# A change to a kernel

A Trainium2 kernel in Tile. Each change is traced through the code before it is run; then its result is given, and at the end why.

## The inputs

From the reference program:

~~~python
D_MODEL = 1024
BATCH = 1
SEQ = 256
DEPTH = 2
DEC_BATCH = 1
DEC_SEQ = 32
PAST_LEN = 512
CHUNK = 64
N_META = 16
H_RET = 4
DK_RET = D_MODEL // 8
DV_RET = 2 * DK_RET
H_SB = 8
D_SB = D_MODEL // 8
Q_BLOCK = 128
POOL_WINDOWS = (2, 4, 8, 16)
N_POOL_GROUPS = 4
D_POOL = D_MODEL
DG_POOL = D_POOL // N_POOL_GROUPS
POOL_BUF = max(POOL_WINDOWS) - 1
N_BRANCH = 3
D_BRANCH = D_MODEL
D_FF = ((8 * D_MODEL // 3 + 127) // 128) * 128
ROPE_BASE = 10000.0
LN_EPS = 1e-5
ALPHA = (2 * DEPTH) ** 0.25
BETA = (8 * DEPTH) ** -0.25
IN_SPLITS = (H_RET * DK_RET, H_RET * DK_RET, H_RET * DV_RET, H_RET * DV_RET,
             H_SB * D_SB, H_SB * D_SB, H_SB * D_SB, D_POOL, N_BRANCH * D_MODEL)
D_IN = sum(IN_SPLITS)
kernel_name = 'hybrid_retention_stickbreak_pool_stream'
_drawn_inputs = setup_inputs
def setup_inputs(seed: int = 0) -> dict:
    key = jax.random.key(seed)
    ks = jax.random.split(key, 20)
    f32 = jnp.float32
    nrm = lambda k, shape: jax.random.normal(k, shape, f32)
    return {
        'x_prompt': nrm(ks[0], (BATCH, SEQ, D_MODEL)),
        'x_sample': nrm(ks[1], (DEC_BATCH, DEC_SEQ, D_MODEL)),
        'cache_sb_k': nrm(ks[2], (DEPTH, DEC_BATCH, PAST_LEN, H_SB, D_SB)),
        'cache_sb_v': nrm(ks[3], (DEPTH, DEC_BATCH, PAST_LEN, H_SB, D_SB)),
        'state_ret': 0.5 * nrm(ks[4], (DEPTH, DEC_BATCH, H_RET, DK_RET, DV_RET)),
        'state_pool': nrm(ks[5], (DEPTH, DEC_BATCH, POOL_BUF, D_POOL)),
        'meta_tokens': nrm(ks[6], (N_META, D_MODEL)),
        'w_in': nrm(ks[7], (DEPTH, D_MODEL, D_IN)) * D_MODEL ** -0.5,
        'ret_norm_g': 1.0 + 0.1 * nrm(ks[8], (DEPTH, H_RET, DV_RET)),
        'pool_mix_w': nrm(ks[9], (DEPTH, N_POOL_GROUPS, DG_POOL, DG_POOL)) * DG_POOL ** -0.5,
        'pool_scale': 1.0 + 0.1 * nrm(ks[10], (DEPTH, D_POOL)),
        'w_branch': nrm(ks[11], (DEPTH, N_BRANCH, D_BRANCH, D_MODEL)) * (D_BRANCH ** -0.5 * BETA),
        'w_out': nrm(ks[12], (DEPTH, D_MODEL, D_MODEL)) * (D_MODEL ** -0.5 * BETA),
        'ffn1_up': nrm(ks[13], (DEPTH, D_MODEL, 2 * D_FF)) * D_MODEL ** -0.5,
        'ffn1_down': nrm(ks[14], (DEPTH, D_FF, D_MODEL)) * (D_FF ** -0.5 * BETA),
        'ffn2_up': nrm(ks[15], (DEPTH, D_MODEL, 2 * D_FF)) * D_MODEL ** -0.5,
        'ffn2_down': nrm(ks[16], (DEPTH, D_FF, D_MODEL)) * (D_FF ** -0.5 * BETA),
        'ln_g': 1.0 + 0.1 * nrm(ks[17], (DEPTH, 3, D_MODEL)),
        'ln_b': 0.02 * nrm(ks[18], (DEPTH, 3, D_MODEL)),
    }
def setup_inputs(seed=0):
    import zlib
    import numpy as np
    out = dict(_drawn_inputs(seed))
    spreads = {}
    factors = {'cache_sb_k': 7.931,
     'cache_sb_v': 3.026,
     'state_pool': 3.698,
     'ret_norm_g': 6.93,
     'pool_scale': 4.793}
    for name, (base, spread) in spreads.items():
        noise = np.random.default_rng([zlib.crc32(name.encode()), seed]).standard_normal(out[name].shape)
        drawn = base * np.exp(spread * noise) if base else spread * noise
        out[name] = jnp.asarray(drawn.astype(out[name].dtype))
    for name, factor in factors.items():
        out[name] = (out[name] * factor).astype(out[name].dtype)
    return out
~~~

## The kernel

This version passes the check below. Parts that the changes do not touch are left out, as marked.

~~~python
import math
from contextlib import ExitStack
import numpy as np
import concourse.bass as bass
import concourse.tile as tile
from concourse import mybir
from concourse._compat import with_exitstack
F32 = mybir.dt.float32
F32R = mybir.dt.float32r
AF = mybir.ActivationFunctionType
ALU = mybir.AluOpType
D = 1024
KD = 8
SEQ = 256
DEPTH = 2
SMP = 32
PAST = 512
META = 16
MP = META + SEQ
T = MP + SMP
HR = 4
DV = 256
HS = 8
POOLB = 15
DFF = 2816
KF = DFF // 128
EPS = 1e-5
ALPHA = (2 * DEPTH) ** 0.25
EPS_S = EPS / (ALPHA * ALPHA)
SCALE = 128.0 ** -0.5
TW = T + 2
UCHUNKS = 16
TPD = 8
NRAW = 5
AHEAD = 3
TPB = 8
NT_T = 16
LN_SET, SIG_SET = "natural_log_exp_and_others", "sigmoid_and_others"
NT_W = 7
def weight_tiles(l):
    out = []
    def chunk(name, pre, ks, n):
        for k in ks:
            out.append((name, pre, k, n))
# ... lines 45 to 73 left out
        chunk("ffn2_up", (l,), range(KD), KF + j)
    for n in range(KD):
        chunk("ffn2_down", (l,), range(KF), n)
    return out
POOL_GROUPS = (3, 2, 1, 0)
POOL_ORDER = tuple(2 * g + i for g in POOL_GROUPS for i in range(2))
def tables():
    t = {}
    t["ident"] = np.eye(128, dtype=np.float32)
    t["ones"] = np.stack([np.full((128, 128), v, np.float32) for v in (1.0 / 256, 1.0 / 1024)], 1)
    i = np.arange(128)
    low = (i[None, :] < i[:, None]).astype(np.float32)
    t["low"] = low
    d1 = np.zeros((128, 416), np.float32)
    d1[:, 16:144] = 1 - low
    d1[:, 288:416] = 1 - low
    t["d1p"] = d1
    r = np.arange(128) % 32
    c = np.arange(32)
    vn = (c[None, :] < r[:, None]).astype(np.float32)
    cm = np.arange(16)
    vm = ((cm[None, :] < r[:, None]) & (r[:, None] < 16)).astype(np.float32)
    vis = np.concatenate([vn, vm], 1)
    t["vis"] = vis
    d1s = np.zeros((128, 560), np.float32)
    d1s[:, 512:] = 1 - vis
    t["d1s"] = d1s
    half = 64
    inv = np.float32(10000.0) ** (-np.arange(half, dtype=np.float32) / np.float32(half))
    pos = np.concatenate([np.arange(MP), META + PAST + np.arange(SMP)]).astype(np.float32)
    ang = (inv[:, None].astype(np.float32) * pos[None, :]).astype(np.float32)
    cos = np.cos(ang).astype(np.float32)
    sin = np.sin(ang).astype(np.float32)
    cos2 = np.concatenate([cos, cos], 0)
    sin2 = np.concatenate([sin, -sin], 0)
    t["rot"] = np.stack([cos2, sin2], 1)
    lg = np.log1p(-np.exp(np.linspace(math.log(1.0 / 32), math.log(1.0 / 512), HR)))
    dec = np.zeros((128, HR, MP), np.float32)
    decc = np.zeros((128, HR, 48), np.float32)
    qsc = np.zeros((128, HR, SMP), np.float32)
    ksc = np.zeros((128, HR, 4), np.float32)
    m = np.arange(128)
    for h in range(HR):
        dl = np.arange(MP)[None, :] - m[:, None]
        dec[:, h] = np.where(dl >= 0, np.exp(lg[h] * np.maximum(dl, 0)), 0)
        dc = np.arange(48)[None, :] - np.arange(48)[:, None]
        same = (np.arange(48)[None, :] < 16) == (np.arange(48)[:, None] < 16)
        decc[:48, h] = np.where((dc >= 0) & same, np.exp(lg[h] * np.maximum(dc, 0)), 0)
        qsc[:, h] = np.exp(lg[h] * (np.arange(SMP) + 1.0))[None, :]
        ksc[:, h, 0] = np.exp(lg[h] * (MP - 1.0 - m))
        ksc[:, h, 1] = np.exp(lg[h] * (MP - 1.0 - 128 - m))
        ksc[:16, h, 2] = np.exp(lg[h] * (15.0 - np.arange(16)))
        ksc[16:48, h, 3] = np.exp(lg[h] * (31.0 - np.arange(32)))
    t["dec"], t["decc"], t["qsc"], t["ksc"] = dec, decc, qsc, ksc
    corr = np.ones((128, 4, 16), np.float32)
    for g in range(4):
        w = 2 ** (g + 1)
        corr[:, g] = (w / np.minimum(np.arange(16) + 1, w))[None, :]
    t["corr"] = corr
    t["eps"] = np.stack([np.full(128, EPS_S), np.full(128, EPS)], 1).astype(np.float32)
    return t, [float(np.exp(lg[h] * 32.0)) for h in range(HR)]
TABLES, GAMMA32 = tables()
TAB_OFF = {}
_o = 0
for _k, _v in TABLES.items():
    TAB_OFF[_k] = (_o, _v.shape[1:])
    _o += int(np.prod(_v.shape[1:]))
TAB_W = _o
VEC_RG, VEC_PS = 96, 112
VEC_W = 128
@with_exitstack
def trunk(ctx, tc, xT, wts, kc_d, vc_d, s0_d, sp_d, vec_d, tab_d, y_d, kv_d, ret_d, pool_d):
    nc = tc.nc
    PSUM = bass.MemoryType.PSUM
    const = ctx.enter_context(tc.tile_pool(name="const", bufs=1))
    quad = ctx.enter_context(tc.tile_pool(name="quad", bufs=21))
    wraw = ctx.enter_context(tc.tile_pool(name="wraw", bufs=NRAW))
    whl = ctx.enter_context(tc.tile_pool(name="whl", bufs=4))
    tmp = ctx.enter_context(tc.tile_pool(name="tmp", bufs=2))
    psd = ctx.enter_context(tc.tile_pool(name="psd", bufs=3, space=PSUM))
    psa = ctx.enter_context(tc.tile_pool(name="psa", bufs=5, space=PSUM))
    V, A, G, PE, SP = nc.vector, nc.scalar, nc.gpsimd, nc.tensor, nc.sync
    def newquad(name, dt=F32):
        return quad.tile([128, 4, TW], dt, tag="q", name=name)
    def pair(name):
        return [newquad(f"{name}{i}") for i in range(2)]
    def pair_r(name):
        return ([newquad(f"{name}h{i}", F32R) for i in range(2)],
                [newquad(f"{name}l{i}", F32R) for i in range(2)])
    def t304(name):
        return tmp.tile([128, T], F32, tag="t", name=name, bufs=NT_T)
    def t560(name):
        return tmp.tile([128, 560], F32, tag="w", name=name, bufs=NT_W)
    def pa():
        return psa.tile([128, 512], F32, tag="a", name="pa")
    def tt(e, out, a, b, op):
        e.tensor_tensor(out=out, in0=a, in1=b, op=op)
    def stt(e, out, a, s, b, op0, op1):
        e.scalar_tensor_tensor(out=out, in0=a, scalar=s, in1=b, op0=op0, op1=op1)
    def act(out, in_, f=AF.Copy, **kw):
        A.activation(out, in_, f, **kw)
    tab = const.tile([128, TAB_W], F32, name="tab")
    vec = const.tile([128, VEC_W], F32, name="vec")
    def TB(k):
        o, s = TAB_OFF[k]
        ap = tab[:, o:o + int(np.prod(s))]
        if len(s) == 2:
            ap = ap.rearrange("p (a b) -> p a b", a=s[0])
        return ap
    ident = TB("ident")
    ntiles = wts.shape[0] * TPD
    raws, his, los = {}, {}, {}
    state = {"raw": 0, "blk": 0, "pos": 0}
    def fetch(i, parts=1):
        if i < wts.shape[0]:
            r = wraw.tile([128, TPD * 128], F32, tag="raw", name="raw")
            w = TPD * 128 // parts
            for j in range(parts):
                SP.dma_start(out=r[:, j * w:j * w + w], in_=wts[i, :, j * w:j * w + w])
            raws[i] = r
    def prep_hi(b, parts=1):
        if b * TPB < ntiles:
            hi = whl.tile([128, TPB * 128], F32R, tag="hi", name="whi", bufs=AHEAD + 2)
            act(hi, raws[b])
            his[b] = hi
    def prep_lo(b):
        if b * TPB < ntiles:
            lo = whl.tile([128, TPB * 128], F32R, tag="lo", name="wlo", bufs=AHEAD + 1)
            tt(V, lo, raws[b], his[b].bitcast(F32), ALU.subtract)
            los[b] = lo
            raws.pop(b)
            fetch(b + NRAW)
    def prep_first(parts, between):
        hi = whl.tile([128, TPB * 128], F32R, tag="hi", name="whi", bufs=AHEAD + 2)
        lo = whl.tile([128, TPB * 128], F32R, tag="lo", name="wlo", bufs=AHEAD + 1)
        w = TPB * 128 // parts
        for j in range(parts):
            p = slice(j * w, j * w + w)
            act(hi[:, p], raws[0][:, p])
            tt(V, lo[:, p], raws[0][:, p], hi[:, p].bitcast(F32), ALU.subtract)
            between(j)
        his[0], los[0] = hi, lo
        raws.pop(0)
        fetch(NRAW)
        prep_hi(1)
        state["blk"] = 1
    def wtile():
        p = state["pos"]
        state["pos"] += 1
        b = p // TPB
        while state["blk"] <= b + AHEAD:
            prep_hi(state["blk"] + 1)
            prep_lo(state["blk"])
            state["blk"] += 1
        his.pop(b - 1, None)
        los.pop(b - 1, None)
        hi, lo = his[b], los[b]
        o = (p % TPB) * 128
        return hi[:, o:o + 128], lo[:, o:o + 128]
    side = []
    def pump(n=2):
        for g in list(side[:n]):
            try:
                next(g)
            except StopIteration:
                side.remove(g)
    def drain():
        while side:
            pump(2)
    later = []
    def defer(n, fn):
        later.append([n, fn])
    def flush_later():
        for e in list(later):
            later.remove(e)
            e[1]()
    def tick():
        for e in list(later):
            e[0] -= 1
            if e[0] <= 0:
                later.remove(e)
                e[1]()
    stages = []
    def start(gen):
        try:
            next(gen)
            stages.append(gen)
        except StopIteration:
            pass
    def advance():
        for g in list(stages):
            try:
                next(g)
            except StopIteration:
                stages.remove(g)
    def settle():
        while stages:
            advance()
    def dense(xs, c0, c1=T, pool=None, nside=2):
        pump(nside)
        tick()
        ps = pa() if pool == "a" else psd.tile([128, 512], F32, tag="d", name="pd")
        n = len(xs)
        o = ps[:, c0:c1]
        for k, (xh, xl) in enumerate(xs):
            wh, wl = wtile()
            PE.matmul(o, wh, xh[:, c0:c1], start=(k == 0), stop=False)
            PE.matmul(o, wh, xl[:, c0:c1], start=False, stop=False)
            PE.matmul(o, wl, xh[:, c0:c1], start=False, stop=(k == n - 1))
        advance()
        return ps
    def hl_list(hl, n):
        return [(hl[0][k // 4][:, k % 4], hl[1][k // 4][:, k % 4]) for k in range(n)]
    def split(hi, lo, src, e=None):
        act(hi, src)
        tt(e or V, lo, src, hi.bitcast(F32), ALU.subtract)
    def rstd0(y, var, eps_i):
        act(y, var, AF.Ln, bias=TB("eps")[:, eps_i:eps_i + 1])
        act(y, y, AF.Exp, scale=-0.5)
    def rstd1(y, t, var, eps_i):
        tt(V, t, y, y, ALU.mult)
        stt(V, t, var, (EPS_S, EPS)[eps_i], t, ALU.add, ALU.mult)
        V.tensor_scalar(out=t, in0=t, scalar1=-0.5, scalar2=1.5, op0=ALU.mult, op1=ALU.add)
        tt(V, y, y, t, ALU.mult)
    def copy_to(dst, x, b):
        if b is None:
            act(dst, x)
        else:
            act(dst, x, AF.Identity, bias=b)
    def sigmoid_to(dst, x, b):
        if b is None:
            act(dst, x, AF.Sigmoid)
        else:
            act(dst, x, AF.Sigmoid, bias=b)
    def mul_to(dst, x, b, y):
        if b is None:
            tt(V, dst, y, x, ALU.mult)
        else:
            stt(V, dst, x, b, y, ALU.add, ALU.mult)
    class Norm:
        def __init__(self, h, c0, gi, final=False):
            self.h, self.c0, self.gi, self.final = h, c0, gi, final
            self.c = slice(c0, T)
            self.gb = vec[:, gi * 16:gi * 16 + 16].rearrange("p (n t) -> p n t", t=2)
            self.s, self.q, self.ready = t304("lns"), t304("lnq"), False
            A.preload_act_table_set(LN_SET)
            self.pending, self.used = [], 0
            if not final:
                self.un = pair_r("un")
                for i in range(2):
                    gb = self.gb[:, 4 * i:4 * i + 4]
                    hi, lo = self.un[0][i][:, :, T:TW], self.un[1][i][:, :, T:TW]
                    act(hi, gb)
                    tt(V, lo, gb, hi.bitcast(F32), ALU.subtract)
        def r(self, n):
            return self.h[n // 4][:, n % 4, self.c]
        def chunk(self, n, ps, scale):
            c, r = self.c, self.r(n)
            stt(V, r, ps[:, c], scale, r, ALU.mult, ALU.add)
            if n == 1:
                self.s0 = t304("ln0")
                tt(G, self.s0[:, c], self.r(0), r, ALU.add)
            elif n == 2:
                p = pa()
                PE.matmul(p[:, c], TB("ones")[:, 0], self.s0[:, c], start=True, stop=True)
                self.piv = t304("lnp")
                act(self.piv[:, c], p[:, c])
            elif n == 3:
                for i in range(4, KD):
                    tt(G, self.r(i), self.r(i), self.piv[:, c], ALU.subtract)
            for i in {3: (0, 1), 4: (2, 3, 4)}.get(n, (n,) if n > 4 else ()):
                start(self.centre(i))
        def centre(self, n):
            c, r = self.c, self.r(n)
            e = V if n >= 6 else G
            if n < 4:
                tt(V, r, r, self.piv[:, c], ALU.subtract)
            if not self.final:
                hi, lo, g = self.un[0][n // 4][:, n % 4, c], self.un[1][n // 4][:, n % 4, c], self.gb[:, n, 0:1]
                act(hi, r, AF.Copy, scale=g)
            sq = t304("sq") if n else self.q
            act(sq[:, c], r, AF.Square)
            if n == 1:
                tt(e, self.s[:, c], self.r(0), r, ALU.add)
            elif n:
                tt(e, self.s[:, c], self.s[:, c], r, ALU.add)
            yield
            if not self.final:
                stt(V, lo, r, g, hi.bitcast(F32), ALU.mult, ALU.subtract)
            if n:
                tt(e, self.q[:, c], self.q[:, c], sq[:, c], ALU.add)
        def stats(self):
            c = self.c
            p1, p2 = pa(), pa()
            PE.matmul(p1[:, c], TB("ones")[:, 1], self.s[:, c], start=True, stop=True)
            PE.matmul(p2[:, c], TB("ones")[:, 1], self.q[:, c], start=True, stop=True)
            self.nm, self.var, self.rs, self.rt = t304("lnn"), t304("lnv"), t304("rs_y"), t304("rs_t")
            nm, v = self.nm[:, c], self.var[:, c]
            V.tensor_scalar(out=nm, in0=p1[:, c], scalar1=-1.0, scalar2=None, op0=ALU.mult)
            tt(V, v, nm, nm, ALU.mult)
            tt(V, v, p2[:, c], v, ALU.subtract)
            rstd0(self.rs[:, c], v, 0)
            if not self.final:
                A.preload_act_table_set(SIG_SET)
        def newton(self):
            c = self.c
            rstd1(self.rs[:, c], self.rt[:, c], self.var[:, c], 0)
        def run(self):
            self.stats()
            yield
            self.newton()
            self.ready = True
            self.hl = pair_r("hn")
            yield
            yield
            for n in range(KD + 2):
                if n < KD:
                    self.scale(n)
                if 1 <= n <= KD:
                    r, gb = self.r(n - 1), self.gb[:, n - 1]
                    act(r, r, AF.Identity, scale=gb[:, 0:1], bias=gb[:, 1:2])
                    act(self.hl[0][(n - 1) // 4][:, (n - 1) % 4, self.c], r)
                if n >= 2:
                    i, j = (n - 2) // 4, (n - 2) % 4
                    hi, lo = self.hl[0][i][:, j, self.c], self.hl[1][i][:, j, self.c]
                    tt(V, lo, self.r(n - 2), hi.bitcast(F32), ALU.subtract)
                yield
        def scale(self, n):
            r = self.r(n)
            tt(G, r, r, self.nm[:, self.c], ALU.add)
            tt(G, r, r, self.rs[:, self.c], ALU.mult)
        def finish(self):
            c = self.c
            settle()
            self.stats()
            for n in range(KD):
                tt(G if n in (2, 5) else V, self.r(n), self.r(n), self.nm[:, c], ALU.add)
            self.newton()
            for n in (2, 0, 1, 3, 5, 4, 6, 7):
                r, gb = self.r(n), self.gb[:, n]
                tt(G if n in (2, 5) else V, r, r, self.rs[:, c], ALU.mult)
                if n % 2:
                    V.tensor_scalar(out=r, in0=r, scalar1=gb[:, 0:1], scalar2=gb[:, 1:2], op0=ALU.mult, op1=ALU.add)
                else:
                    act(r, r, AF.Identity, scale=gb[:, 0:1], bias=gb[:, 1:2])
                if n in (1, 3, 4, 7):
                    j = {1: 0, 3: 2, 4: 4, 7: 6}[n]
                    SP.dma_start(out=y_d[j // 4, :, j % 4:j % 4 + 2], in_=self.h[j // 4][:, j % 4:j % 4 + 2, META:T])
        def value(self, ps, c0):
            c = slice(c0, T)
            cc = tmp.tile([128, 2], F32, tag="cc", name="cc", bufs=8)
            V.tensor_copy(cc, ps[:, T:TW])
            t = t304("un")
            stt(V, t[:, c], self.nm[:, c], cc[:, 0:1], ps[:, c], ALU.mult, ALU.add)
            tt(G, t[:, c], t[:, c], self.rs[:, c], ALU.mult)
            return t, cc[:, 1:2]
        def dense(self, c0, epi):
            i = self.used
            self.used += 1
            if i >= UCHUNKS:
                ps = dense(hl_list(self.hl, KD), c0)
                start(epi(ps, None))
                return
            ps = dense(hl_list(self.un, KD), c0, TW, pool="a" if i in (3, 4, 5) else None)
            if i == 0:
                self.gen = self.run()
                side.insert(0, self.gen)
            self.pending.append((ps, c0, epi))
            if i == UCHUNKS - 1:
                while self.gen in side:
                    pump(1)
            k = 0
            while self.ready and self.pending and (k < 2 or i == UCHUNKS - 1):
                p, o, e = self.pending.pop(0)
                start(e(*self.value(p, o)))
                k += 1
    class Plain:
        def __init__(self, hl):
            self.hl = hl
        def dense(self, c0, epi):
            start(epi(dense(hl_list(self.hl, KD), c0), None))
    def ffn(h, src, gi, c0, final):
        c = slice(c0, T)
        nq = (KF + 3) // 4
        sh = [newquad(f"sh{i}", F32R) for i in range(nq)]
        sl = [newquad(f"sl{i}", F32R) for i in range(nq)]
        def gate(box):
            def epi(x, b):
                sg = t304("sg")
                if b is not None:
                    yield
                sigmoid_to(sg[:, c], x[:, c], b)
                if b is not None:
                    yield
                mul_to(sg[:, c], x[:, c], b, sg[:, c])
                box.append(sg)
            return epi
        def up(box, j):
            def epi(x, b):
                if b is not None:
                    yield
                    yield
                sg = box.pop()
                mul_to(sg[:, c], x[:, c], b, sg[:, c])
                hi, lo = sh[j // 4][:, j % 4, c], sl[j // 4][:, j % 4, c]
                act(hi, sg[:, c])
                yield
                tt(G if b is None else V, lo, sg[:, c], hi.bitcast(F32), ALU.subtract)
            return epi
# ... lines 483 to 494 left out
    def sb_load(l, g):
        kc = [newquad("kc") for _ in range(2)]
        vc = [newquad("vc") for _ in range(2)]
        for i in range(2):
            SP.dma_start(out=kc[i].rearrange("p a b -> p (a b)")[:, 0:1024], in_=kc_d[l, 2 * g + i])
            SP.dma_start(out=vc[i].rearrange("p a b -> p (a b)")[:, 0:1024], in_=vc_d[l, 2 * g + i])
        return kc, vc
    def flat(q):
        return q.rearrange("p a b -> p (a b)")
    def vt_of(vt, i):
        return flat(vt[i // 2])[:, (i % 2) * 512:(i % 2) * 512 + 512]
    def v_transposes(vs, i, vt):
        p = pa()
        src = vs[:, i]
        PE.transpose(p[:, 0:128], src[:, 16:144], ident)
        PE.transpose(p[:, 128:256], src[:, 144:272], ident)
        PE.transpose(p[0:32, 256:384], src[:, 0:32], ident)
        PE.transpose(p[0:32, 384:512], src[:, 272:304], ident)
        o = vt_of(vt, i)
        act(o[:, 0:256], p[:, 0:256])
        V.tensor_copy(o[0:32, 256:512], p[0:32, 256:512])
    def sb_sample(c0, ks, qs, kc, vc, vt, oh, ol):
        meta = c0 == 0
        W = 560 if meta else 544
# ... lines 519 to 526 left out
        X = t560("X")
        Y = t560("Y")
# ... lines 529 to 534 left out
        V.tensor_tensor_scan(out=rev(X), data0=rev(X), data1=rev(TB("d1s")), initial=1.0,
                             op0=ALU.mult, op1=ALU.max)
# ... lines 537 to 539 left out
        p2 = pa()
# ... lines 541 to 570 left out
    def sb_prompt(ks, qs, vt, i, oh, ol):
# ... lines 572 to 574 left out
        X = t560("X")
        Y = t560("Y")
        W = 416
# ... lines 578 to 582 left out
        V.tensor_tensor_scan(out=rev(X), data0=rev(X), data1=rev(TB("d1p")), initial=1.0,
                             op0=ALU.mult, op1=ALU.max)
        tt(V, Y[:, 0:W - 1], Y[:, 0:W - 1], X[:, 1:W], ALU.mult)
        yield
        p, p2 = pa(), pa()
# ... lines 588 to 603 left out
    def rotary(dst, c0, scale=None):
        def epi(ps, b):
            c = slice(c0, T)
            cos, sin = TB("rot")[:, 0, c], TB("rot")[:, 1, c]
            t = t304("rt")
            for o, a, r in ((dst[:, c], ps[:, c], cos), (t[0:64, c], ps[64:128, c], sin[64:128]),
                            (t[64:128, c], ps[0:64, c], sin[0:64])):
                if scale is None:
                    tt(V, o, a, r, ALU.mult)
                else:
                    stt(V, o, a, scale, r, ALU.mult, ALU.mult)
            tt(G, dst[:, c], dst[:, c], t[:, c], ALU.add)
            yield
        return epi
    def vr_transposes(vr, j, vt):
        p = pa()
        src = vr[j // 4][:, j % 4]
        PE.transpose(p[:, 0:128], src[:, 0:128], ident)
        PE.transpose(p[:, 128:256], src[:, 128:256], ident)
        PE.transpose(p[0:48, 256:384], src[:, 256:304], ident)
        o = flat(vt[j // 2])[:, 0:768].rearrange("p (a b) -> p a b", a=3)[:, :, (j % 2) * 128:(j % 2) * 128 + 128]
        act(o[:, 0:2], p[:, 0:256].rearrange("p (a b) -> p a b", a=2))
        V.tensor_copy(o[0:48, 2], p[0:48, 256:384])
    def ret_head(l, c0, h, qr, kr, vt, s0, od, var):
        vth = flat(vt[h])[:, 0:768].rearrange("p (a b) -> p a b", a=3)
        p = pa()
        q, k = qr[:, h], kr[:, h]
        PE.matmul(p[:, c0:272], k[:, 0:128], q[:, c0:272], start=True, stop=True)
        PE.matmul(p[:, 272:416], k[:, 128:256], q[:, 128:272], start=True, stop=True)
        PE.matmul(p[0:48, 416:464], k[:, 256:304], q[:, 256:304], start=True, stop=True)
        at = t560("at")
        dec = TB("dec")[:, h]
        tt(V, at[:, c0:272], p[:, c0:272], dec[:, c0:272], ALU.mult)
        tt(V, at[:, 272:416], p[:, 272:416], dec[:, 0:144], ALU.mult)
        tt(V, at[0:48, 416:464], p[0:48, 416:464], TB("decc")[0:48, h], ALU.mult)
        qd = tmp.tile([128, SMP], F32, tag="qd", name="qd")
        tt(G, qd, q[:, 272:304], TB("qsc")[:, h], ALU.mult)
        yield
        pk = pa()
        PE.transpose(pk[:, 0:128], k[:, 0:128], ident)
        PE.transpose(pk[:, 128:256], k[:, 128:256], ident)
        PE.transpose(pk[0:48, 256:384], k[:, 256:304], ident)
        kt = t560("kt")
        sc = TB("ksc")[:, h]
        V.tensor_scalar(out=kt[:, 0:128], in0=pk[:, 0:128], scalar1=sc[:, 0:1], scalar2=None, op0=ALU.mult)
        V.tensor_scalar(out=kt[:, 128:256], in0=pk[:, 128:256], scalar1=sc[:, 1:2], scalar2=None, op0=ALU.mult)
        V.tensor_scalar(out=kt[0:48, 256:384], in0=pk[0:48, 256:384], scalar1=sc[0:48, 2:3], scalar2=None, op0=ALU.mult)
        V.tensor_scalar(out=kt[0:48, 384:512], in0=pk[0:48, 256:384], scalar1=sc[0:48, 3:4], scalar2=None, op0=ALU.mult)
        o = od[h // 2]
        for e in range(2):
            po = pa()
            s = slice(128 * e, 128 * e + 128)
            PE.matmul(po[:, c0:272], vth[:, 0, s], at[:, c0:272], start=True, stop=False)
            PE.matmul(po[:, 272:304], flat(s0)[:, h * 256 + 128 * e:h * 256 + 128 * e + 128], qd,
                      start=False, stop=False)
            PE.matmul(po[:, 128:272], vth[:, 1, s], at[:, 272:416], start=False, stop=False)
            PE.matmul(po[:, 256:304], vth[0:48, 2, s], at[0:48, 416:464], start=False, stop=True)
            act(o[:, 2 * (h % 2) + e, c0:T], po[:, c0:T])
        c = slice(c0, T)
        o0, o1 = o[:, 2 * (h % 2), c], o[:, 2 * (h % 2) + 1, c]
        sm = t304("rsm")
        tt(V, sm[:, c], o0, o1, ALU.add)
        yield
        pst = pa()
        PE.matmul(pst[:, 0:256], kt[:, 0:128], vth[:, 0], start=True, stop=False)
        PE.matmul(pst[:, 0:256], kt[:, 128:256], vth[:, 1], start=False, stop=False)
        PE.matmul(pst[:, 0:256], kt[0:16, 256:384], vth[0:16, 2], start=False, stop=True)
        PE.matmul(pst[:, 256:512], kt[0:48, 384:512], vth[0:48, 2], start=True, stop=True)
        st = t560("st")[:, 0:512]
        act(st[:, 0:256], pst[:, 0:256])
        stt(V, st[:, 256:512], flat(s0)[:, h * 256:h * 256 + 256], GAMMA32[h], pst[:, 256:512],
            ALU.mult, ALU.add)
        G.dma_start(out=ret_d[l, h], in_=st)
        pm = pa()
        PE.matmul(pm[:, c], TB("ones")[:, 0], sm[:, c], start=True, stop=True)
        tt(V, o0, o0, pm[:, c], ALU.subtract)
        tt(V, o1, o1, pm[:, c], ALU.subtract)
        s0q, s1q = t304("sq"), t304("sq")
        act(s0q[:, c], o0, AF.Square)
        act(s1q[:, c], o1, AF.Square)
        tt(G, s0q[:, c], s0q[:, c], s1q[:, c], ALU.add)
        yield
        pv = pa()
        PE.matmul(pv[:, c], TB("ones")[:, 0], s0q[:, c], start=True, stop=True)
        act(var[:, h, c], pv[:, c])
    def ret_finish(c0, od, var, gs, oh, ol):
        c = slice(c0, T)
        y = newquad("rsy")
        t = newquad("rst")
        A.preload_act_table_set(LN_SET)
        rstd0(y[:, :, c], var[:, :, c], 1)
        A.preload_act_table_set(SIG_SET)
        yield
        for k in range(2):
            b = slice(2 * k, 2 * k + 2)
            rstd1(y[:, b, c], t[:, b, c], var[:, b, c], 1)
            yield
            last = None
            for j in [*range(4 * k, 4 * k + 4), None]:
                if j is not None:
                    o = od[j // 4][:, j % 4, c]
                    hi, lo = oh[j // 4][:, j % 4, c], ol[j // 4][:, j % 4, c]
                    tt(V, o, o, y[:, j // 2, c], ALU.mult)
                    tt(V, o, o, gs[j // 4][:, j % 4, c], ALU.mult)
                    act(hi, o)
                if last:
                    tt(V, last[0], last[1], last[2].bitcast(F32), ALU.subtract)
                last = (lo, o, hi)
                yield
    def inter(a, b):
        gens = [a, b]
        while gens:
            for g in list(gens):
                try:
                    next(g)
                except StopIteration:
                    gens.remove(g)
            yield
    def ret_all(l, c0, qr, kr, vtr, s0, od, var, gs, rh, rl):
        for k in range(2):
            yield from inter(*[ret_head(l, c0, 2 * k + i, qr, kr, vtr, s0, od, var) for i in range(2)])
        for i in range(2):
            rh.append(newquad("rh", F32R))
            rl.append(newquad("rl", F32R))
        yield from ret_finish(c0, od, var, gs, rh, rl)
    def pool_chunk(l, n, ps, sp, pl, ph, plo, np_, c0):
# ... lines 730 to 741 left out
        lo = 0
        for k in range(g + 1):
            d = dsts[k % 2]
            lo2 = lo + st
            tt(G, d[:, lo2:336], src[:, lo2:336], src[:, lo2 - st:336 - st], ALU.add)
            src, st, lo = d, st * 2, lo2
        if c0 == 0:
            tt(G, src[:, 16:32], src[:, 16:32], TB("corr")[:, g], ALU.mult)
        pd = t304("pd")
        def rest():
            stt(V, pd[:, c0:272], src[:, 16 + c0:288], 1.0 / w, u[:, 16 + c0:288], ALU.mult, ALU.subtract)
            stt(V, pd[:, 272:304], src[:, 304:336], 1.0 / w, u[:, 304:336], ALU.mult, ALU.subtract)
            c = slice(c0, T)
            split(ph[n // 4][:, n % 4, c], plo[n // 4][:, n % 4, c], pd[:, c])
        defer(3, rest)
    def branch(b, hl, br, c0, mix, mhl):
        c = slice(c0, T)
        bs = hl_list(br, KD)
        def fin(n, gt, pp):
            m = mix[n // 4][:, n % 4, c]
            if b == 1:
                tt(V, m, gt[:, c], pp[:, c], ALU.mult)
                return
            tt(V, gt[:, c], gt[:, c], pp[:, c], ALU.mult)
            late = mhl is not None and n == KD - 1
            if not late:
                yield
            tt(V if late else G, m, m, gt[:, c], ALU.add)
            if mhl is not None:
                if not late:
                    yield
                hi, lo = mhl[0][n // 4][:, n % 4, c], mhl[1][n // 4][:, n % 4, c]
                act(hi, m)
                if not late:
                    yield
                tt(V, lo, m, hi.bitcast(F32), ALU.subtract)
        for n in range(KD):
            pg = dense(hl, c0)
            gt = t304("gt")
            act(gt[:, c], pg[:, c], AF.Sigmoid)
            start(fin(n, gt, dense(bs, c0)))
    with tc.manual_schedule():
        fetch(0, 4)
        h = pair("x")
        for n in range(KD):
            A.dma_start(out=h[n // 4][:, n % 4, 0:T], in_=xT[n // 4, :, n % 4])
        for i in range(1, NRAW):
            fetch(i)
        A.dma_start(out=vec, in_=vec_d)
        A.dma_start(out=tab, in_=tab_d)
        hl = pair_r("x")
        def split_x(j):
            for n in (2 * j, 2 * j + 1):
                split(hl[0][n // 4][:, n % 4, 0:T], hl[1][n // 4][:, n % 4, 0:T], h[n // 4][:, n % 4, 0:T])
        prep_first(4, split_x)
        src = Plain(hl)
        for l in range(DEPTH):
            last = l == DEPTH - 1
            c0 = META if last else 0
            c = slice(c0, T)
            nrm = ffn(h, src, l * 3, 0, False)
            oh, ol = [], []
            for g in range(2):
                kc, vc = sb_load(l, g)
                ks, vs, qs = newquad("ks"), newquad("vs"), newquad("qs")
                vt = [newquad("vt") for _ in range(2)]
                def k_epi(i, ks=ks, g=g):
                    def epi(x, b):
                        if b is not None:
                            yield
                        copy_to(ks[:, i, 0:T], x[:, 0:T], b)
                        if i == 3:
                            defer(3, lambda: SP.dma_start(out=kv_d[l, 0, g], in_=ks[:, :, 0:T]))
                    return epi
                def v_epi(i, vs=vs, vt=vt, g=g):
                    def epi(x, b):
                        if b is not None:
                            yield
                        copy_to(vs[:, i, 0:T], x[:, 0:T], b)
                        defer(2, lambda: v_transposes(vs, i, vt))
                        if i == 3:
                            defer(3, lambda: SP.dma_start(out=kv_d[l, 1, g], in_=vs[:, :, 0:T]))
                    return epi
                def q_epi(i, qs=qs):
                    def epi(x, b):
                        if b is not None:
                            yield
                        copy_to(qs[:, i, c], x[:, c], b)
                    return epi
                for i in range(4):
                    nrm.dense(0, k_epi(i))
                for i in range(4):
                    nrm.dense(0, v_epi(i))
                for i in range(4):
                    nrm.dense(c0, q_epi(i))
                oh.append(newquad("oh", F32R))
                ol.append(newquad("ol", F32R))
                def sb_tasks(g=g, ks=ks, qs=qs, kc=kc, vc=vc, vt=vt):
                    settle()
                    side.append(sb_sample(c0, ks, qs, kc, vc, vt, oh[g], ol[g]))
                    for i in range(4):
                        side.append(sb_prompt(ks, qs, vt, i, oh[g], ol[g]))
# ... lines 844 to 852 left out
            s0 = newquad("s0")
            SP.dma_start(out=flat(s0)[:, 0:1024], in_=s0_d[l])
            for j in range(KD):
                p = dense(xs, 0)
                act(vr[j // 4][:, j % 4, 0:T], p[:, 0:T])
                if j % 2 == 0:
                    vtr.append(newquad("vtr"))
                defer(2, lambda j=j: vr_transposes(vr, j, vtr))
            gs = pair("gs")
            for j in range(KD):
                p = dense(xs, c0)
                sg = t304("sg")
                act(sg[:, c], p[:, c], AF.Sigmoid)
                rg = vec[:, VEC_RG + l * 8 + j:VEC_RG + l * 8 + j + 1]
                stt(V, gs[j // 4][:, j % 4, c], p[:, c], rg, sg[:, c], ALU.mult, ALU.mult)
            drain()
            od = pair("od")
            var = newquad("var")
            rh, rl = [], []
            side.append(ret_all(l, c0, qr, kr, vtr, s0, od, var, gs, rh, rl))
            mix = pair("mix")
            branch(1, xs, (oh, ol), c0, mix, None)
            settle()
            sp = tmp.tile([128, 8, 16], F32, tag="spool", name="spool", bufs=1)
            SP.dma_start(out=sp, in_=sp_d[l])
            np_ = tmp.tile([128, 2, 8, POOLB], F32, tag="npool", name="npool", bufs=1)
            ph, plo = pair_r("pl")
            for n in POOL_ORDER:
                p = dense(xs, 0)
                pool_chunk(l, n, p, sp, None, ph, plo, np_, c0)
            defer(4, lambda np_=np_: SP.dma_start(out=pool_d[l], in_=np_))
            drain()
            branch(0, xs, (rh, rl), c0, mix, None)
            oph, opl = pair_r("op")
            for g in POOL_GROUPS:
                ps2 = [(ph[(2 * g + k) // 4][:, (2 * g + k) % 4], plo[(2 * g + k) // 4][:, (2 * g + k) % 4])
                       for k in range(2)]
                for i in range(2):
                    n = 2 * g + i
                    p = dense(ps2, c0)
                    s = vec[:, VEC_PS + l * 8 + n:VEC_PS + l * 8 + n + 1]
                    hi, lo = oph[n // 4][:, n % 4, c], opl[n // 4][:, n % 4, c]
                    act(hi, p[:, c], AF.Copy, scale=s)
                    stt(V, lo, p[:, c], s, hi.bitcast(F32), ALU.mult, ALU.subtract)
            mhl = pair_r("mx")
            branch(2, xs, (oph, opl), c0, mix, mhl)
            settle()
            ms = hl_list(mhl, KD)
            nrm = Norm(h, c0, l * 3 + 1)
            for n in range(KD):
                p = dense(ms, c0)
                nrm.chunk(n, p, 1.0 / ALPHA)
            settle()
            src = ffn(h, nrm, l * 3 + 2, c0, last)
        flush_later()
        src.finish()
def kernel(**inputs):
# ... lines 910 to 912 left out
    x = np.concatenate([a["meta_tokens"], a["x_prompt"][0], a["x_sample"][0]], 0)
    xT = x.T.reshape(2, 4, 128, T).transpose(0, 2, 1, 3)
    tiles = [t for l in range(DEPTH) for t in weight_tiles(l)]
    wts = np.empty((len(tiles) // TPD, 128, TPD, 128), np.float32)
    for i, (name, pre, k, n) in enumerate(tiles):
        wts[i // TPD, :, i % TPD] = a[name][pre][k * 128:k * 128 + 128, n * 128:n * 128 + 128]
    wts = wts.reshape(len(tiles) // TPD, 128, TPD * 128)
    kc = a["cache_sb_k"][:, 0].reshape(DEPTH, PAST, 4, 2, 128).transpose(0, 2, 4, 3, 1).reshape(DEPTH, 4, 128, 1024)
    vc = (a["cache_sb_v"][:, 0].reshape(DEPTH, 4, 128, 4, 2, 128).transpose(0, 3, 2, 4, 1, 5)
          .reshape(DEPTH, 4, 128, 1024))
    s0 = a["state_ret"][:, 0].transpose(0, 2, 1, 3).reshape(DEPTH, 128, HR * DV)
    sp = np.zeros((DEPTH, 128, 8, 16), np.float32)
    sp[:, :, :, 1:] = a["state_pool"][:, 0].reshape(DEPTH, POOLB, 8, 128).transpose(0, 3, 2, 1)
    lngb = np.stack([a["ln_g"].reshape(48, 128).T, a["ln_b"].reshape(48, 128).T], 2).reshape(128, 96)
    vec = np.concatenate([lngb,
                          a["ret_norm_g"].reshape(16, 128).T, a["pool_scale"].reshape(16, 128).T], 1)
    tab = np.concatenate([v.reshape(128, -1) for v in TABLES.values()], 1)
    arrays = {"xT": xT, "wts": wts, "kc": kc, "vc": vc, "s0": s0, "sp": sp, "vec": vec, "tab": tab}
    arrays = {"in_" + k: np.ascontiguousarray(v, dtype=v.dtype) for k, v in arrays.items()}
    outs = {"out_y": (2, 128, 4, T - META), "out_kv": (DEPTH, 2, 2, 128, 4, T),
            "out_ret": (DEPTH, HR, 128, 512), "out_pool": (DEPTH, 128, 2, 8, POOLB)}
    nc = bacc.Bacc("TRN2", target_bir_lowering=False, num_devices=1)
    args = [nc.dram_tensor(k, v.shape, mybir.dt.from_np(v.dtype), kind="ExternalInput").ap()
            for k, v in arrays.items()]
    args += [nc.dram_tensor(k, s, F32, kind="ExternalOutput").ap() for k, s in outs.items()]
# ... lines 938 to 944 left out
    return tuple(np.ascontiguousarray(v) for v in (
        y[None, :SEQ], y[None, SEQ:], kv[0][:, :, :MP], kv[1][:, :, :MP], ret[..., 0, :], pool[0],
        kv[0][:, :, MP:], kv[1][:, :, MP:], ret[..., 1, :], pool[1]))
~~~

## The check

Each version is built for the chip and then run in the instruction-level simulator with its race detector on. The run must end, and the outputs must be finite and agree with the reference within bounds. A version can fail by a data race, a semaphore race, a deadlock, NaN or inf, wrong values, a read of memory that it has not written, or a refusal by the build. The simulator fills memory that was never written with NaN and refuses most reads of bytes that still belong to an earlier tile. Tile gives a tile its slot at its first write; tiles of one tag take their slots in the order in which the code first writes them, while other ready work may be reordered; a deadlock over slots is found when the kernel is built. The race detector takes semaphore waits and drains, with what follows from them, as order. Queue order serves between TensorE's matmuls and transposes, except in the row-tile case below; on another engine it does not order a compute instruction's write after an earlier compute instruction's read, whatever the distance. It also counts as data races, when nothing orders them, two engines on one PSUM bank and 32-partition quadrant, reads included; two matmuls from different row tiles of one tiling mode into one bank and quadrant; and two Pool instructions in which different Q7 cores both read or both write the same 16 partitions, the cores being counted from each operand's start partition. A wait on an engine's compute instruction covers its earlier compute instructions. Most reads of SBUF or PSUM bytes last written under another tensor's name are refused, padding included.

## Change 1, to the kernel above

~~~diff
--- before.py
+++ after.py
@@ -80,7 +80,7 @@
 def tables():
     t = {}
     t["ident"] = np.eye(128, dtype=np.float32)
-    t["ones"] = np.stack([np.full((128, 128), v, np.float32) for v in (1.0 / 256, 1.0 / 1024)], 1)
+    t["ones"] = np.full((128, 128), 1.0 / 1024, np.float32)
     i = np.arange(128)
     low = (i[None, :] < i[:, None]).astype(np.float32)
     t["low"] = low
@@ -160,8 +160,8 @@
     def pair_r(name):
         return ([newquad(f"{name}h{i}", F32R) for i in range(2)],
                 [newquad(f"{name}l{i}", F32R) for i in range(2)])
-    def t304(name):
-        return tmp.tile([128, T], F32, tag="t", name=name, bufs=NT_T)
+    def t304(name, dt=F32):
+        return tmp.tile([128, T], dt, tag="t", name=name, bufs=NT_T)
     def t560(name):
         return tmp.tile([128, 560], F32, tag="w", name=name, bufs=NT_W)
     def pa():
@@ -174,6 +174,7 @@
         A.activation(out, in_, f, **kw)
     tab = const.tile([128, TAB_W], F32, name="tab")
     vec = const.tile([128, VEC_W], F32, name="vec")
+    onesr = const.tile([128, 2, 128], F32R, name="onesr")
     def TB(k):
         o, s = TAB_OFF[k]
         ap = tab[:, o:o + int(np.prod(s))]
@@ -184,14 +185,11 @@
     ntiles = wts.shape[0] * TPD
     raws, his, los = {}, {}, {}
     state = {"raw": 0, "blk": 0, "pos": 0}
-    def fetch(i, parts=1):
+    def fetch(i):
         if i < wts.shape[0]:
-            r = wraw.tile([128, TPD * 128], F32, tag="raw", name="raw")
-            w = TPD * 128 // parts
-            for j in range(parts):
-                SP.dma_start(out=r[:, j * w:j * w + w], in_=wts[i, :, j * w:j * w + w])
-            raws[i] = r
-    def prep_hi(b, parts=1):
+            raws[i] = wraw.tile([128, TPD * 128], F32, tag="raw", name="raw")
+            SP.dma_start(out=raws[i], in_=wts[i])
+    def prep_hi(b):
         if b * TPB < ntiles:
             hi = whl.tile([128, TPB * 128], F32R, tag="hi", name="whi", bufs=AHEAD + 2)
             act(hi, raws[b])
@@ -203,15 +201,24 @@
             los[b] = lo
             raws.pop(b)
             fetch(b + NRAW)
-    def prep_first(parts, between):
+    def begin(h, hl):
+        A.preload_act_table_set(SIG_SET)
+        raws[0] = wraw.tile([128, TPD * 128], F32, tag="raw", name="raw")
+        parts = ((0, 2), (2, 4), (4, 8))
+        for a, b in parts:
+            q = slice(a % 4, a % 4 + b - a)
+            SP.dma_start(out=raws[0][:, a * 128:b * 128], in_=wts[0, :, a * 128:b * 128])
+            SP.dma_start(out=h[a // 4][:, q, 0:T], in_=xT[a // 4, :, q])
+        for i in range(1, NRAW):
+            fetch(i)
         hi = whl.tile([128, TPB * 128], F32R, tag="hi", name="whi", bufs=AHEAD + 2)
         lo = whl.tile([128, TPB * 128], F32R, tag="lo", name="wlo", bufs=AHEAD + 1)
-        w = TPB * 128 // parts
-        for j in range(parts):
-            p = slice(j * w, j * w + w)
+        for a, b in parts:
+            p = slice(a * 128, b * 128)
             act(hi[:, p], raws[0][:, p])
             tt(V, lo[:, p], raws[0][:, p], hi[:, p].bitcast(F32), ALU.subtract)
-            between(j)
+            for n in range(a, b):
+                split(hl[0][n // 4][:, n % 4, 0:T], hl[1][n // 4][:, n % 4, 0:T], h[n // 4][:, n % 4, 0:T])
         his[0], los[0] = hi, lo
         raws.pop(0)
         fetch(NRAW)
@@ -310,6 +317,16 @@
             tt(V, dst, y, x, ALU.mult)
         else:
             stt(V, dst, x, b, y, ALU.add, ALU.mult)
+    def split_t(x):
+        n = x.shape[-1]
+        hi, lo = t304("st_hi", F32R)[:, 0:n], t304("st_lo", F32R)[:, 0:n]
+        split(hi, lo, x)
+        return hi, lo
+    def mean(i, parts, c):
+        p = pa()
+        PE.matmul(p[:, c], onesr[:, i], parts[0], start=True, stop=False)
+        PE.matmul(p[:, c], onesr[:, i], parts[1], start=False, stop=True)
+        return p
     class Norm:
         def __init__(self, h, c0, gi, final=False):
             self.h, self.c0, self.gi, self.final = h, c0, gi, final
@@ -331,11 +348,11 @@
             c, r = self.c, self.r(n)
             stt(V, r, ps[:, c], scale, r, ALU.mult, ALU.add)
             if n == 1:
-                self.s0 = t304("ln0")
+                self.s0 = t304("ln0", F32R)
                 tt(G, self.s0[:, c], self.r(0), r, ALU.add)
             elif n == 2:
                 p = pa()
-                PE.matmul(p[:, c], TB("ones")[:, 0], self.s0[:, c], start=True, stop=True)
+                PE.matmul(p[:, c], onesr[:, 0], self.s0[:, c], start=True, stop=True)
                 self.piv = t304("lnp")
                 act(self.piv[:, c], p[:, c])
             elif n == 3:
@@ -353,6 +370,9 @@
                 act(hi, r, AF.Copy, scale=g)
             sq = t304("sq") if n else self.q
             act(sq[:, c], r, AF.Square)
+            if self.final and n == KD - 1:
+                self.sq = sq
+                return
             if n == 1:
                 tt(e, self.s[:, c], self.r(0), r, ALU.add)
             elif n:
@@ -362,15 +382,12 @@
                 stt(V, lo, r, g, hi.bitcast(F32), ALU.mult, ALU.subtract)
             if n:
                 tt(e, self.q[:, c], self.q[:, c], sq[:, c], ALU.add)
-        def stats(self):
+        def stats(self, p1, p2):
             c = self.c
-            p1, p2 = pa(), pa()
-            PE.matmul(p1[:, c], TB("ones")[:, 1], self.s[:, c], start=True, stop=True)
-            PE.matmul(p2[:, c], TB("ones")[:, 1], self.q[:, c], start=True, stop=True)
             self.nm, self.var, self.rs, self.rt = t304("lnn"), t304("lnv"), t304("rs_y"), t304("rs_t")
             nm, v = self.nm[:, c], self.var[:, c]
+            act(v, p1[:, c], AF.Square)
             V.tensor_scalar(out=nm, in0=p1[:, c], scalar1=-1.0, scalar2=None, op0=ALU.mult)
-            tt(V, v, nm, nm, ALU.mult)
             tt(V, v, p2[:, c], v, ALU.subtract)
             rstd0(self.rs[:, c], v, 0)
             if not self.final:
@@ -379,7 +396,10 @@
             c = self.c
             rstd1(self.rs[:, c], self.rt[:, c], self.var[:, c], 0)
         def run(self):
-            self.stats()
+            c = self.c
+            parts = [split_t(x[:, c]) for x in (self.s, self.q)]
+            yield
+            self.stats(*[mean(1, p, c) for p in parts])
             yield
             self.newton()
             self.ready = True
@@ -404,21 +424,25 @@
             tt(G, r, r, self.rs[:, self.c], ALU.mult)
         def finish(self):
             c = self.c
-            settle()
-            self.stats()
+            p1, p2 = pa(), pa()
+            one = TB("ones")
+            PE.matmul(p1[:, c], one, self.s[:, c], start=True, stop=False)
+            PE.matmul(p2[:, c], one, self.q[:, c], start=True, stop=False)
+            PE.matmul(p1[:, c], one, self.r(KD - 1), start=False, stop=True)
+            PE.matmul(p2[:, c], one, self.sq[:, c], start=False, stop=True)
+            self.stats(p1, p2)
             for n in range(KD):
                 tt(G if n in (2, 5) else V, self.r(n), self.r(n), self.nm[:, c], ALU.add)
             self.newton()
-            for n in (2, 0, 1, 3, 5, 4, 6, 7):
+            for n in (2, 0, 1, 5, 3, 4, 7, 6):
                 r, gb = self.r(n), self.gb[:, n]
-                tt(G if n in (2, 5) else V, r, r, self.rs[:, c], ALU.mult)
-                if n % 2:
+                tt(G if n in (2, 5, 7) else V, r, r, self.rs[:, c], ALU.mult)
+                if n in (1, 4, 6):
                     V.tensor_scalar(out=r, in0=r, scalar1=gb[:, 0:1], scalar2=gb[:, 1:2], op0=ALU.mult, op1=ALU.add)
                 else:
                     act(r, r, AF.Identity, scale=gb[:, 0:1], bias=gb[:, 1:2])
-                if n in (1, 3, 4, 7):
-                    j = {1: 0, 3: 2, 4: 4, 7: 6}[n]
-                    SP.dma_start(out=y_d[j // 4, :, j % 4:j % 4 + 2], in_=self.h[j // 4][:, j % 4:j % 4 + 2, META:T])
+            for n in (0, 1, 2, 3, 4, 5, 6, 7):
+                SP.dma_start(out=y_d[n // 4, :, n % 4], in_=self.h[n // 4][:, n % 4, META:T])
         def value(self, ps, c0):
             c = slice(c0, T)
             cc = tmp.tile([128, 2], F32, tag="cc", name="cc", bufs=8)
@@ -663,6 +687,7 @@
         o0, o1 = o[:, 2 * (h % 2), c], o[:, 2 * (h % 2) + 1, c]
         sm = t304("rsm")
         tt(V, sm[:, c], o0, o1, ALU.add)
+        sm = split_t(sm[:, c])
         yield
         pst = pa()
         PE.matmul(pst[:, 0:256], kt[:, 0:128], vth[:, 0], start=True, stop=False)
@@ -674,8 +699,7 @@
         stt(V, st[:, 256:512], flat(s0)[:, h * 256:h * 256 + 256], GAMMA32[h], pst[:, 256:512],
             ALU.mult, ALU.add)
         G.dma_start(out=ret_d[l, h], in_=st)
-        pm = pa()
-        PE.matmul(pm[:, c], TB("ones")[:, 0], sm[:, c], start=True, stop=True)
+        pm = mean(0, sm, c)
         tt(V, o0, o0, pm[:, c], ALU.subtract)
         tt(V, o1, o1, pm[:, c], ALU.subtract)
         s0q, s1q = t304("sq"), t304("sq")
@@ -683,8 +707,9 @@
         act(s1q[:, c], o1, AF.Square)
         tt(G, s0q[:, c], s0q[:, c], s1q[:, c], ALU.add)
         yield
-        pv = pa()
-        PE.matmul(pv[:, c], TB("ones")[:, 0], s0q[:, c], start=True, stop=True)
+        sq = split_t(s0q[:, c])
+        yield
+        pv = mean(0, sq, c)
         act(var[:, h, c], pv[:, c])
     def ret_finish(c0, od, var, gs, oh, ol):
         c = slice(c0, T)
@@ -781,19 +806,12 @@
             act(gt[:, c], pg[:, c], AF.Sigmoid)
             start(fin(n, gt, dense(bs, c0)))
     with tc.manual_schedule():
-        fetch(0, 4)
-        h = pair("x")
-        for n in range(KD):
-            A.dma_start(out=h[n // 4][:, n % 4, 0:T], in_=xT[n // 4, :, n % 4])
-        for i in range(1, NRAW):
-            fetch(i)
-        A.dma_start(out=vec, in_=vec_d)
-        A.dma_start(out=tab, in_=tab_d)
-        hl = pair_r("x")
-        def split_x(j):
-            for n in (2 * j, 2 * j + 1):
-                split(hl[0][n // 4][:, n % 4, 0:T], hl[1][n // 4][:, n % 4, 0:T], h[n // 4][:, n % 4, 0:T])
-        prep_first(4, split_x)
+        h, hl = pair("x"), pair_r("x")
+        begin(h, hl)
+        defer(6, lambda: SP.dma_start(out=vec, in_=vec_d))
+        defer(9, lambda: SP.dma_start(out=tab, in_=tab_d))
+        G.memset(onesr[:, 0], 1.0 / 256)
+        G.memset(onesr[:, 1], 1.0 / 1024)
         src = Plain(hl)
         for l in range(DEPTH):
             last = l == DEPTH - 1
@@ -889,7 +907,7 @@
                        for k in range(2)]
                 for i in range(2):
                     n = 2 * g + i
-                    p = dense(ps2, c0)
+                    p = dense(ps2, c0, pool="a" if i else None)
                     s = vec[:, VEC_PS + l * 8 + n:VEC_PS + l * 8 + n + 1]
                     hi, lo = oph[n // 4][:, n % 4, c], opl[n // 4][:, n % 4, c]
                     act(hi, p[:, c], AF.Copy, scale=s)
~~~

### Trace

1. The hunks in order.
 - `tables`: "ones" becomes one [128,128] block of 1/1024; `TAB_W` drops by 128 words.
 - `t304` takes a dtype; new const tile `onesr`, F32R [128,2,128].
 - `fetch`, `prep_hi`: the parts argument goes. `prep_first` becomes `begin`, with x and block 0 loaded on SP.
 - New `split_t` (two tag "t" tiles) and `mean` (one psa bank, two matmuls).
 - `Norm.chunk`: `s0` becomes F32R. `centre`: final chunk 7 returns early. `stats` takes p1 and p2; `run` gains a yield; `finish` loses `settle()` and uses eight DMAs.
 - `ret_head`: splits and one more yield. Start-up: vec and tab deferred, `onesr` memset. Pool mix: odd i uses psa.

2. Does SBUF still fit? Bytes per partition, padded to 32:
 - quad 21·4896 = 102816; wraw 20480; whl 9·4096 = 36864; t 16·1216 = 19456; w 7·2240 = 15680.
 - qd 256, cc 256, spool 512, npool 960. Subtotal 197280.
 - tab was 3634 words, 14536, padded 14560. It is now 3506 words, 14024, padded 14048.
 - vec 512, `onesr` 1024. The sum is 212864; before it was 212352.

 The Trainium skill's SBUF page gives about 208 KiB usable, 212992 bytes. 128 bytes remain. A further small tile in an omitted line could break this; the printed tiles fit.

3. Start-up. Parts (0,2), (2,4), (4,8): `q` is 0:2, 2:4, 0:4, with h[0], h[0], h[1]; raw columns 0:256, 256:512, 512:1024. All eight chunks and the whole block are covered before `act(hi[:, p], ...)`. Fetches 1 to 4 fill raw slots 2 to 5; `fetch(NRAW)` follows the last read of raw 0. No wait cycle.

4. Are vec and tab read before their deferred DMAs? `tick()` runs once per dense, so vec is issued at dense 6 and tab at dense 9. The first ffn has 44 up chunks. `Norm.__init__` reads vec; its call inside ffn is in the omitted part. Elsewhere Norm is built just before the down chunks. Rotary, transposes, `rstd0` and stats are later. `ident = TB("ident")` only makes a view. No printed line reads either early.

5. `onesr`: Pool writes both halves in SBUF by memset; 1/256 and 1/1024 are powers of two, hence exact. The first reader is chunk 2 of the first Norm, under the same name, so Tile orders it. The output dtype is F32R, as the matmul operand needs. The Trainium skill does not say whether memset takes float32r; no printed rule refuses it.

6. Precision. `split_t` writes hi rounded and lo as the remainder; `mean` adds both in one bank with start on the first and stop on the second. `s0` is only rounded, but it makes `piv`, which is subtracted from all eight chunks; LayerNorm removes a common shift. Variance is E[q] − mean², and the square of p1 equals the square of nm.

7. `stats` now reads p1 on both ACT and Vector. Could this be a bank conflict? The skill's PSUM page makes simultaneous reads a collision, but Tile serializes same-bank pairs of two engines within a tensor. The bank accesses are ordered.

8. `finish` without `settle()`: is sq6 in q? `chunk(6)` starts `centre(6)`, which yields; `advance()` at the end of dense 7 runs `self.q += sq6`. Then `centre(7)` stores `self.sq` and returns before either sum. `finish` adds `self.r(7)` and `self.sq` by matmul. p1 and p2 are separate banks, each with one start and one stop, so interleaving clears nothing. s holds 0..6 plus 7 once. The count is right.

9. `run`, one pump later. Dense 1 splits, dense 2 does stats, dense 3 newton and ready. Unnormalized outputs: 0, 1, 2 in psd (three slots), 3, 4, 5 in psa. After dense 3 four are pending and two leave; after 4, one stays; after 5, none. Chunk 6 takes psd slot 0, already read by `value`. The 15 generator steps fall on pumps 1 to 15, and chunk 15 has the `while self.gen in side` loop. Before the split, `settle()` completes q for chunk 7.

10. Tag "t", 16 slots. In run: s, q and four parts make 6; the parts die at the matmuls preceding the stats writes. During catch-up: nm, rs, about five "un" and three "sg", near 10. In `ret_head` two heads hold four parts, then s0q and s1q each, plus gt: at most about 10. No slot cycle.

11. Quads, 21 slots. A head pair now takes 5 steps instead of 4. var is first written at step 5, after vtr 0 and 1 are read at step 3. od[1] at step 7: h 2, hn 4, oh/ol 4, vtr 2, s0, kr, gs 2, od 2, var, mix 1 gives 20. Step 11 starts `ret_finish`: 17 live, then rsy, rst, rh0, rl0 make 21. rh1 comes at step 19, after od[0], gs[0] and oh/ol are free. ph[1] at dense 20 and ph[0] at 24 fit as well. In Norm, the last hn quad is written at dense 11, still before the second `sb_load`. Omitted lines limit the stick-breaking part of this count.

12. Output: DMA n reads h chunk n, 288 columns, into `y_d[n//4, :, n%4]`, all after the scale. V handles 1, 4, 6 and ACT the rest; each chunk has one mult and one affine. The pool mix alternates psd and psa, with each bank read immediately.

13. Weighing: no fault follows from printed lines. The riskiest new access is `onesr`, for its 1 KiB in nearly full SBUF and its F32R memset; the smaller "ones" table and the two memsets before the layer loop close it. The other open point is the removed `settle()`, closed by `advance()` in dense. The forecast is a pass, with space or a builder rule the likeliest miss.

Verdict before the run: it passes the check (chance of passing: 72 in 100).

### Result

The version was refused by the build.

~~~text
AssertionError: memset: ap has dtype dt.float32r, which MEMSET cannot write (the compiler back end fails NEFF generation with NCC_IXCG864, an ISA check); memset a float32 bitcast of the access pattern instead, ap.bitcast(dt.float32), which fills it with the constant's float32 bits (a float32r matmul truncates the low 12 mantissa bits of whatever the tile holds)
  line 957, in kernel: trunk(tc, *args)
  line 813, in trunk: G.memset(onesr[:, 0], 1.0 / 256)
~~~

## Trying a fix

The message says that MEMSET cannot write an access pattern of dtype float32r. Change 1 allocates `onesr` as F32R and passes `onesr[:, 0]` to `G.memset`, so the build stops at line 813, the first of two such calls; `onesr[:, 1]` on the next line has the same slip and would be refused next. Step 5 of the trace looked at this dtype question but let it pass. The repair can write both halves through a float32 view and leave the tile F32R for the matmuls in `mean` and `Norm.chunk`. Writing float32 bits loses nothing here: 1/256 and 1/1024 are powers of two, so the low 12 mantissa bits that the message says are truncated are zero. A separate float32 tile and a rounding copy would cost scarce SBUF.

~~~diff
--- before.py
+++ after.py
@@ -811,6 +811,6 @@
         defer(6, lambda: SP.dma_start(out=vec, in_=vec_d))
         defer(9, lambda: SP.dma_start(out=tab, in_=tab_d))
-        G.memset(onesr[:, 0], 1.0 / 256)
-        G.memset(onesr[:, 1], 1.0 / 1024)
+        G.memset(onesr[:, 0].bitcast(F32), 1.0 / 256)
+        G.memset(onesr[:, 1].bitcast(F32), 1.0 / 1024)
         src = Plain(hl)
         for l in range(DEPTH):
~~~

Both memsets now write float32, the form the message asks for, into the same bytes of the same tile, so Tile still orders them before the matmuls and the values are exact. No space is added. What remains is whatever the refusal hid: the nearly full SBUF with 128 bytes to spare, the slot order of the quads and tag "t", and the removed `settle()`. The trace's counts close these on printed lines, so a pass is likelier than not. Chance of passing: 80 in 100.

The patched version was refused by the build.

~~~text
ValueError: Not enough space for pool "tmp" with 36.25 kb per partition, max_allocated=0 in MemoryType.SB. There was 36.21875 kb per partition left
  Pool allocated at kernel.py:152
  line 957, in kernel: trunk(tc, *args)
~~~

### A second try, on top of the first

The first fault is gone: the build now gets past both memsets and stops where pool space is assigned, a second fault that the refusal hid. Pool "tmp" needs 36.25 kb, which is 37120 bytes: 19456 for "t", 15680 for "w", and 1984 for `qd`, `cc`, `spool` and `npool`. Only 36.21875 kb, or 37088 bytes, is left, so 32 bytes are missing. Step 2 counted 128 spare, so 160 bytes are likely taken outside its list. Change 1 adds 1024 bytes for `onesr` and gives back only 512 of the "ones" table. That table now repeats `onesr[:, 1]`, bit for bit, and its only printed reader is `finish`. Dropping it frees 512 bytes. Fewer slots for `cc` would free the 32 bytes too, but would tighten slot reuse.

~~~diff
--- before.py
+++ after.py
@@ -81,5 +81,4 @@
     t = {}
     t["ident"] = np.eye(128, dtype=np.float32)
-    t["ones"] = np.full((128, 128), 1.0 / 1024, np.float32)
     i = np.arange(128)
     low = (i[None, :] < i[:, None]).astype(np.float32)
@@ -426,5 +425,5 @@
             c = self.c
             p1, p2 = pa(), pa()
-            one = TB("ones")
+            one = onesr[:, 1].bitcast(F32)
             PE.matmul(p1[:, c], one, self.s[:, c], start=True, stop=False)
             PE.matmul(p2[:, c], one, self.q[:, c], start=True, stop=False)
~~~

`tab` falls from 3506 to 3378 words, padded 14048 to 13536 bytes, so 512 bytes return against 32 missing and the total equals the original's 212352. `finish` reads the same exact 1/1024 as float32, so its matmuls keep one dtype and their values. The risks are a reader of "ones" in a left-out line, which is unlikely, and the slot counts and the removed `settle()`, which no run has yet reached. A pass is likelier than not. Chance of passing: 80 in 100.

The patched version passed the check.

The pass confirms that both refusals are cured, with no order added. The 512-byte table in `tab` is given up; `onesr` still holds 1/1024 exactly. The pass bears out the guess that no left-out line needs "ones", but does not settle where the 160 bytes went. The first forecast's "128 bytes to spare" was false: 32 were missing. The patched version was not run on a chip.

## Why change 1 failed

Two rules decide the case, and both come from the builder. MEMSET judges the dtype of the access pattern that it writes, whatever dtype the tile's reader needs. A pool must also fit whole in the SBUF that the other allocations leave.

Before the change, no printed line was a memset, and the printed F32R tiles were written by `act`, `tt` and `stt`. The averaging constants came in with `tab` by DMA as float32. The printed tiles then took 212352 bytes. The second refusal leaves room for 212832, so that version had 480 bytes to spare; the change added 512.

On a chip. The build refuses this version, so no program exists and nothing reaches a chip.

The trace in hindsight. Step 5 went wrong. It named the right operand and closed with "no printed rule refuses it". The absence of a rule was taken as permission, and the matmul's need of an F32R operand was treated as if it made the writer legal. Step 13 named the F32R memset as a risk and closed it with the position of the memsets, which answers order and not dtype. The exact rule needed knowledge of the builder, but this was the first printed memset into such a tile, with no bitcast.

Step 2 went wrong too. Its sum of 212864 recounts, yet it took the skill's "about 208 KiB" as an exact limit and concluded that "the printed tiles fit". It warned of a further small tile in a left-out line, and step 13 then closed the space risk with the smaller "ones" table, although that table returned only half of what `onesr` took. With so thin a margin the space should have stayed open, as the forecast's "space or a builder rule the likeliest miss" partly left it.

Step 4 misnames one place: the printed `nrm = Norm(h, c0, l * 3 + 1)` stands before the `dense(ms, c0)` chunks, not before down chunks. Neither refusal turns on it.

The start-up slices of step 3 and the 15 generator steps of step 9 recount correctly.

To carry over. When a change adds a memset into a float32r tile, check the dtype of the access pattern that the memset itself writes, apart from what the matmul reading the tile needs. MEMSET cannot write float32r, while a float32 bitcast of the same tile is accepted. When SBUF is nearly full, a small margin under an approximate limit does not show that every pool fits.
